# A change to a kernel

A Trainium2 kernel in raw Bass. Each change is traced through the code before it is run; then its result is given, and at the end why.

## The inputs

From the reference program:

~~~python
D_MODEL = 1024
BATCH = 1
SEQ = 512
DEPTH = 2
N_MIXERS = 2
N_RET_LAYERS = (DEPTH + 1) // 2
N_DSA_LAYERS = DEPTH // 2
D_FF = 2816
RMS_EPS = 1e-6
RET_HEADS = 4
RET_DK = D_MODEL // RET_HEADS
RET_DV = 2 * RET_DK
RET_CHUNK = 128
ROT_BASE = 10000.0
RET_IN = 2 * RET_HEADS * RET_DK + 2 * RET_HEADS * RET_DV
DSA_HEADS = 8
DSA_HEAD_DIM = D_MODEL // DSA_HEADS
DSA_Q_RANK = 256
DSA_KV_RANK = 256
IDX_HEADS = 8
IDX_DIM = 64
TOPK_MAX = 256
Q_BLOCK = 128
DSA_IN = DSA_Q_RANK + DSA_KV_RANK + IDX_DIM + IDX_HEADS
kernel_name = 'hybrid_retention_dsa_macaron'
_drawn_inputs = setup_inputs
def setup_inputs(seed: int = 0) -> dict:
    key = jax.random.key(seed)
    ks = iter(jax.random.split(key, 32))
    def w(shape, fan_in):
        return jax.random.normal(next(ks), shape, jnp.float32) * (fan_in ** -0.5)
    def gain(shape):
        return 1.0 + 0.02 * jax.random.normal(next(ks), shape, jnp.float32)
    NR, ND = N_RET_LAYERS, N_DSA_LAYERS
    return {
        'x': jax.random.normal(next(ks), (BATCH, SEQ, D_MODEL), jnp.float32),
        'norm_ffn1': gain((DEPTH, D_MODEL)),
        'w_ffn1_in': w((DEPTH, D_MODEL, 2 * D_FF), D_MODEL),
        'w_ffn1_out': w((DEPTH, D_FF, D_MODEL), D_FF),
        'norm_mix': gain((DEPTH, D_MODEL)),
        'norm_ffn2': gain((DEPTH, D_MODEL)),
        'w_ffn2_in': w((DEPTH, D_MODEL, 2 * D_FF), D_MODEL),
        'w_ffn2_out': w((DEPTH, D_FF, D_MODEL), D_FF),
        'ret_w_in': w((NR, D_MODEL, RET_IN), D_MODEL),
        'ret_w_out': w((NR, RET_HEADS * RET_DV, D_MODEL), RET_HEADS * RET_DV),
        'dsa_w_in': w((ND, D_MODEL, DSA_IN), D_MODEL),
        'dsa_q_norm': gain((ND, DSA_Q_RANK)),
        'dsa_kv_norm': gain((ND, DSA_KV_RANK)),
        'dsa_w_uq': w((ND, DSA_Q_RANK, DSA_HEADS * DSA_HEAD_DIM), DSA_Q_RANK),
        'dsa_w_qidx': w((ND, DSA_Q_RANK, IDX_HEADS * IDX_DIM), DSA_Q_RANK),
        'dsa_kidx_g': gain((ND, IDX_DIM)),
        'dsa_kidx_b': 0.02 * jax.random.normal(next(ks), (ND, IDX_DIM), jnp.float32),
        'dsa_w_uk': w((ND, DSA_KV_RANK, DSA_HEADS, DSA_HEAD_DIM), DSA_KV_RANK),
        'dsa_w_uv': w((ND, DSA_KV_RANK, DSA_HEADS, DSA_HEAD_DIM), DSA_KV_RANK),
        'dsa_w_out': w((ND, DSA_HEADS * DSA_HEAD_DIM, D_MODEL), DSA_HEADS * DSA_HEAD_DIM),
        'final_norm': gain((D_MODEL,)),
    }
def setup_inputs(seed=0):
    import zlib
    import numpy as np
    out = dict(_drawn_inputs(seed))
    spreads = {}
    factors = {'norm_ffn1': 3.043,
     'norm_ffn2': 4.071,
     'dsa_q_norm': 5.059,
     'dsa_kv_norm': 8.0,
     'dsa_kidx_g': 5.427,
     'dsa_kidx_b': 5.04,
     'final_norm': 2.95}
    for name, (base, spread) in spreads.items():
        noise = np.random.default_rng([zlib.crc32(name.encode()), seed]).standard_normal(out[name].shape)
        drawn = base * np.exp(spread * noise) if base else spread * noise
        out[name] = __import__('jax').numpy.asarray(drawn.astype(out[name].dtype))
    for name, factor in factors.items():
        out[name] = (out[name] * factor).astype(out[name].dtype)
    return out
~~~

## The kernel

This version passes the check below. Parts that the changes do not touch are left out, as marked.

~~~python
from contextlib import ExitStack
import numpy as np
import concourse.bass as bass
from concourse import mybir
P = 128
D_MODEL, SEQ, D_FF = 1024, 512, 2816
EPS = 1e-6
CHUNKS = D_MODEL // P
BLOCKS = SEQ // P
FF_TILES = D_FF // P
RET_HEADS, RET_DK, RET_DV = 4, 256, 512
ROT_BASE = 10000.0
RET_TILES = RET_HEADS * RET_DV // P
V_TILES = RET_DV // P
HEADS, HEAD_DIM = 8, 128
RANK = 256
IDX_HEADS, IDX_DIM = 8, 64
IDX_COLS = IDX_DIM + IDX_HEADS
TOP_K = min(256, SEQ // 4)
MASKED, TAKEN = -3.0e38, -3.4e38
UNSELECTED = -1.0e37
UNIT = 2048
HALF_TILES = FF_TILES // 2
OUT_UNIT = HALF_TILES * P
FFN_IN_UNITS, FFN_OUT_UNITS = FF_TILES, 2 * CHUNKS
FFN_UNITS = FFN_IN_UNITS + FFN_OUT_UNITS
RET_HEAD_UNITS = 6
RET_IN_UNITS, RET_OUT_UNITS = RET_HEADS * RET_HEAD_UNITS, CHUNKS
DSA_OUT_UNITS = 4
DSA_SIZES = [UNIT, CHUNKS * IDX_COLS, UNIT // 2, UNIT // 2, RANK // P * IDX_HEADS * IDX_DIM] \
    + [UNIT] * (3 + DSA_OUT_UNITS)
DSA_UNITS = len(DSA_SIZES)
assert DSA_UNITS % 2 == 0
SUBLAYERS = ("ffn", "ret", "ffn", "ffn", "dsa", "ffn")
UNITS_OF = {"ffn": FFN_UNITS, "ret": RET_IN_UNITS + RET_OUT_UNITS, "dsa": DSA_UNITS}
FIRST_UNIT = [sum(UNITS_OF[k] for k in SUBLAYERS[:s]) for s in range(len(SUBLAYERS) + 1)]
TILES_OF = {"ffn": FF_TILES, "ret": RET_TILES, "dsa": 0}
FIRST_TILE = [sum(TILES_OF[k] for k in SUBLAYERS[:s]) for s in range(len(SUBLAYERS) + 1)]
STATS = []
for _s, _kind in enumerate(SUBLAYERS):
    STATS.append(("norm", _s))
    if _kind == "ret":
        STATS += [("head", h) for h in range(RET_HEADS)]
STATS.append(("norm", len(SUBLAYERS)))
POOL_CHUNKS = CHUNKS // 2
FP32, FP32R = mybir.dt.float32, mybir.dt.float32r
ALU = mybir.AluOpType
ACT = mybir.ActivationFunctionType
def stat_count(which):
    return STATS.index(which) + 1
def broadcast_count(which):
    dsa = ("norm", SUBLAYERS.index("dsa"))
    return len([w for w in STATS[:stat_count(which)] if w != dsa])
def square_ops(which):
    if which == ("norm", 0):
        return 2 + 2 * POOL_CHUNKS
    return {"norm": 1 + 2 * CHUNKS, "head": V_TILES - 1}[which[0]]
def squares_before(which):
    return sum(square_ops(w) for w in STATS[:STATS.index(which)])
def hybrid_trunk_kernel(nc, x_in, w_ffn_in, w_ffn_out, w_ret_in, w_ret_out, w_dsa, w_dsa_idx,
                        gains_in, rotary_in, decay_in, out):
    with ExitStack() as ctx:
        build(nc, ctx, x_in, w_ffn_in, w_ffn_out, w_ret_in, w_ret_out, w_dsa, w_dsa_idx,
              gains_in, rotary_in, decay_in, out)
def build(nc, ctx, x_in, w_ffn_in, w_ffn_out, w_ret_in, w_ret_out, w_dsa, w_dsa_idx,
          gains_in, rotary_in, decay_in, out):
    top = (nc.sbuf_base + 63) // 64 * 64
    def place(name, width, dtype=FP32):
        nonlocal top
        t = nc.alloc_sbuf_tensor_at(name, [P, width], dtype, offset=top)
        top += (4 * width + 31) // 32 * 32
        return t
    x_res = place("x_res", CHUNKS * SEQ)
    xn_hi = place("xn_hi", CHUNKS * SEQ, FP32R)
    xn_lo = place("xn_lo", CHUNKS * SEQ, FP32R)
    w_raw = [place(f"w_raw{n}", UNIT) for n in range(2)]
    w_hi = [place(f"w_hi{n}", UNIT, FP32R) for n in range(2)]
    w_lo = [place(f"w_lo{n}", UNIT, FP32R) for n in range(2)]
    temp_at = top
    temp = place("temp", 4 * SEQ)
    r_norm = place("r_norm", SEQ)
    square = place("square", SEQ)
    square_sum = place("square_sum", SEQ)
    identity = place("identity", P)
    ones = place("ones", P)
    diagonal = place("diagonal", SEQ)
    GAINS = 7 * CHUNKS + 6
    gains = place("gains", GAINS)
    minus_half = place("minus_half", 16)
    mean_sq = place("mean_sq", BLOCKS)
    r_col = place("r_col", BLOCKS)
    head_r_col = place("head_r_col", BLOCKS)
    arena = top
    gated_hi = place("gated_hi", FF_TILES * SEQ, FP32R)
    gated_lo = place("gated_lo", FF_TILES * SEQ, FP32R)
    rot_cos = place("rot_cos", SEQ)
    rot_sin = place("rot_sin", SEQ)
    decay = place("decay", SEQ)
    after_tables = top
    top = arena
    ret_hi = place("ret_hi", RET_TILES * SEQ, FP32R)
    ret_lo = place("ret_lo", RET_TILES * SEQ, FP32R)
    q_rot = place("q_rot", 2 * SEQ)
    k_rot = place("k_rot", 2 * SEQ)
    v_tok = place("v_tok", BLOCKS * RET_DV)
    from_key = [sum(SEQ - P * i for i in range(j)) for j in range(BLOCKS + 1)]
    to_query = [sum(P * (i + 1) for i in range(b)) for b in range(BLOCKS + 1)]
    scores = place("scores", from_key[BLOCKS])
    r_head = place("r_head", SEQ)
    assert top <= arena + 8 * FF_TILES * SEQ
    top = arena
    q_heads = place("q_heads", HEADS * SEQ)
    o_hi = nc.alloc_sbuf_tensor_at("o_hi", [P, HEADS * SEQ], FP32R, offset=arena)
    k_heads = place("k_heads", HEADS * SEQ)
    v_at = top
    v_heads = place("v_heads", BLOCKS * D_MODEL)
    latents = nc.alloc_sbuf_tensor_at("latents", [P, 2 * BLOCKS * RANK], FP32, offset=v_at)
    o_lo = nc.alloc_sbuf_tensor_at("o_lo", [P, HEADS * SEQ], FP32R, offset=top)
    latent_hi = [place(f"latent_hi{n}", SEQ, FP32R) for n in range(4)]
    latent_lo = [place(f"latent_lo{n}", SEQ, FP32R) for n in range(4)]
    k_idx = place("k_idx", SEQ)
    q_idx = place("q_idx", IDX_HEADS * IDX_DIM // P * SEQ)
    idx_scores = place("idx_scores", to_query[BLOCKS])
    select_bias = place("select_bias", to_query[BLOCKS])
    probs_t = [place(f"probs_t{n}", SEQ) for n in range(3)]
    k_tok = place("k_tok", BLOCKS * IDX_DIM)
    k_twice = place("k_twice", BLOCKS * P)
    idx_w = place("idx_w", BLOCKS * IDX_HEADS)
    k_mean = place("k_mean", BLOCKS)
    sum_sq = place("sum_sq", 3 * BLOCKS)
    mean_sq3 = place("mean_sq3", 3 * BLOCKS)
    r_col3 = place("r_col3", 3 * BLOCKS)
    best8 = place("best8", 8)
    minus_max = place("minus_max", 4)
    row_sum = place("row_sum", 4)
    row_inv = place("row_inv", 4)
    bank = [ctx.enter_context(nc.psum_tensor(f"bank{n}", [P, SEQ], FP32)) for n in range(8)]
    def sem(name):
        return ctx.enter_context(nc.semaphore(name))
    x_loaded = [sem(f"x_loaded{n}") for n in range(CHUNKS // 2)]
    gains_loaded, rotary_loaded = sem("gains_loaded"), sem("rotary_loaded")
    gate0_loaded = sem("gate0_loaded")
    gate0_hi_made, gate0_lo_made = sem("gate0_hi_made"), sem("gate0_lo_made")
    x_squared, x_squares_added = sem("x_squared"), sem("x_squares_added")
    decay_loaded, decay_reloaded = sem("decay_loaded"), sem("decay_reloaded")
    raw_loaded = [sem(f"raw_loaded{n}") for n in range(2)]
    w_hi_made, w_lo_made = sem("w_hi_made"), sem("w_lo_made")
    unit_done = sem("unit_done")
    half_done = sem("half_done")
    x_updated = sem("x_updated")
    xn_hi_made, xn_lo_made = sem("xn_hi_made"), sem("xn_lo_made")
    squares_done = sem("squares_done")
    stat_done = sem("stat_done")
    mean_done = sem("mean_done")
    r_col_done = sem("r_col_done")
    diagonal_done = sem("diagonal_done")
    broadcast_done = sem("broadcast_done")
    r_ready = sem("r_ready")
    temp_filled = sem("temp_filled")
    silu_done = sem("silu_done")
    gated_done = sem("gated_done")
    gated_hi_made, gated_lo_made = sem("gated_hi_made"), sem("gated_lo_made")
    vector_step = sem("vector_step")
    rotary_scaled = sem("rotary_scaled")
    qk_done, qk_rotated = sem("qk_done"), sem("qk_rotated")
    v_scaled = sem("v_scaled")
    scores_done, scores_decayed = sem("scores_done"), sem("scores_decayed")
    ret_out_done = sem("ret_out_done")
    ret_squared = sem("ret_squared")
    consts_made = sem("consts_made")
    latents_copied, latents_squared, latents_scaled = (
        sem("latents_copied"), sem("latents_squared"), sem("latents_scaled"))
    idx_done = sem("idx_done")
    k_copied, k_centred, k_squared, k_scaled = (
        sem("k_copied"), sem("k_centred"), sem("k_squared"), sem("k_scaled"))
    mean3_done, r_col3_done = sem("mean3_done"), sem("r_col3_done")
    latents_turned, k_turned = sem("latents_turned"), sem("k_turned")
    latent_hi_made, latent_lo_made, k_idx_made = (
        sem("latent_hi_made"), sem("latent_lo_made"), sem("k_idx_made"))
    q_idx_done, q_idx_copied = sem("q_idx_done"), sem("q_idx_copied")
    dots_done, relu_done, weighted = sem("dots_done"), sem("relu_done"), sem("weighted")
    causal_done, bias_made = sem("causal_done"), sem("bias_made")
    proj_done, proj_copied = sem("proj_done"), sem("proj_copied")
    logits_done, max_done, exp_done, probs_done = (
        sem("logits_done"), sem("max_done"), sem("exp_done"), sem("probs_done"))
    probs_turned, probs_t_copied = sem("probs_turned"), sem("probs_t_copied")
    o_done, o_hi_made, o_lo_made = sem("o_done"), sem("o_hi_made"), sem("o_lo_made")
    y_done = sem("y_done")
    stored = sem("stored")
    block = ctx.enter_context(nc.Block())
    STAT_BANK = 7
    DSA_BLOCKS = range(TOP_K // P, BLOCKS)
    DOTS = [(b, hh) for b in DSA_BLOCKS for hh in range(IDX_HEADS)]
    DOT_BANKS = (4, 5, 6, 7)
    PROJ_BANKS = (0, 1, 4, 5)
    STEPS = [(b, h) for b in range(BLOCKS) for h in range(HEADS)]
    EARLY_ROUNDS, FIRST_ROUND_STEP = 2, 6
    Q_IDX_TILES = IDX_HEADS * IDX_DIM // P
    def cols(t, i, width=SEQ):
        return t[:, bass.ts(i, width)]
    def tile(t, i):
        return t[:, i * P:(i + 1) * P]
    def unit_size(u):
        for s, kind in enumerate(SUBLAYERS):
            n = u - FIRST_UNIT[s]
            if n < UNITS_OF[kind]:
                if kind == "ffn" and n >= FFN_IN_UNITS:
                    return OUT_UNIT
                return DSA_SIZES[n] if kind == "dsa" else UNIT
    def gain(norm, k):
        return gains[:, bass.ds(norm * CHUNKS + k, 1)]
    def squares_of(e):
        return cols((q_rot, k_rot)[e // 2], e % 2)
    def latent_bank(n):
        return bank[(5, 6, 2, 3)[n]]
    def scores_of(b):
        return idx_scores[:, to_query[b]:to_query[b + 1]]
    def step_bufs(i):
        keys = P * (STEPS[i][0] + 1)
        return (keys, bank[i % 3][:, :keys], cols(temp, i % 4)[:, :keys], bank[3 + i % 2][:, :keys],
                probs_t[i % 3][:, :keys], slice(i % 4, i % 4 + 1))
    def four_heads(t, q):
        part = t[:, :].rearrange("p (h t) -> p h t", h=HEADS)
        return part[:, 4 * (q % 2):4 * (q % 2) + 4, P * (q // 2):P * (q // 2 + 1)]
    def results_bank(q):
        return bank[5 + q % 3]
    @block.sync
    def _(sp):
        def load(u, source, pair=0):
            if u >= 2:
                sp.wait_ge(w_lo_made, u - 1 + 2 * pair)
            sp.dma_start(w_raw[u % 2][:, :source.shape[-1]], source).then_inc(raw_loaded[u % 2], 16)
        for s, kind in enumerate(SUBLAYERS):
            u0 = FIRST_UNIT[s]
            if kind == "ffn":
                f = SUBLAYERS[:s].count("ffn")
                first = 0
                if s == 0:
                    half = UNIT // 2
                    sp.dma_start(gains[:, :], gains_in).then_inc(gains_loaded, 16)
                    for k in range(0, CHUNKS, 2):
                        sp.dma_start(x_res[:, k * SEQ:(k + 2) * SEQ], x_in[:, k * SEQ:(k + 2) * SEQ])\
                            .then_inc(x_loaded[k // 2], 16)
                        if k == 0:
                            sp.dma_start(w_raw[0][:, :half], w_ffn_in[0][:, :half])\
                                .then_inc(gate0_loaded, 16)
                    sp.dma_start(w_raw[0][:, half:], w_ffn_in[0][:, half:]).then_inc(raw_loaded[0], 16)
                    load(1, w_ffn_in[1])
                    sp.dma_start(rot_cos[:, :], rotary_in[0]).then_inc(rotary_loaded, 16)
                    sp.dma_start(rot_sin[:, :], rotary_in[1]).then_inc(rotary_loaded, 16)
                    sp.dma_start(decay[:, :], decay_in[0]).then_inc(decay_loaded, 16)
                    first = 1
                with sp.Fori(0, FFN_IN_UNITS // 2 - first) as i:
                    for n in range(2):
                        load(u0 + 2 * first + n, w_ffn_in[2 * i + (f * FFN_IN_UNITS + 2 * first + n)], i)
                with sp.Fori(0, FFN_OUT_UNITS // 2) as i:
                    for n in range(2):
                        load(u0 + FFN_IN_UNITS + n, w_ffn_out[2 * i + (f * FFN_OUT_UNITS + n)], i)
            elif kind == "ret":
                with sp.Fori(0, RET_IN_UNITS // 2) as i:
                    for n in range(2):
                        load(u0 + n, w_ret_in[2 * i + n], i)
                with sp.Fori(0, RET_OUT_UNITS // 2) as i:
                    for n in range(2):
                        load(u0 + RET_IN_UNITS + n, w_ret_out[2 * i + n], i)
            else:
                half, idx = UNIT // 2, DSA_SIZES[1]
                sources = [w_dsa[0], w_dsa_idx[:, :idx], w_dsa[1][:, :half], w_dsa[1][:, half:],
                           w_dsa_idx[:, idx:]] + [w_dsa[n] for n in range(2, 5 + DSA_OUT_UNITS)]
                for n, source in enumerate(sources):
                    load(u0 + n, source)
        for k in range(CHUNKS):
            sp.wait_ge(y_done, k + 1)
            sp.dma_start(out[:, k, :], cols(x_res, k)).then_inc(stored, 16)
        sp.wait_ge(stored, 16 * CHUNKS)
    @block.gpsimd
    def _(pool):
        nc.gpsimd.memset(minus_half[:, :], -0.5).then_inc(consts_made, 1)
        nc.gpsimd.memset(ones[:, :], 1.0).then_inc(consts_made, 1)
        nc.gpsimd.memset(identity[:, :], 0.0).then_inc(consts_made, 1)
        pool.wait_ge(consts_made, 3)
        nc.gpsimd.affine_select(out=identity[:, :], in_=identity[:, :], compare_op=ALU.not_equal,
                                fill=1.0, base=0, pattern=[[-1, P]],
                                channel_multiplier=1).then_inc(consts_made, 1)
        def sum_norm_squares(s, chunk_ready):
            before = squares_before(("norm", s))
            nc.gpsimd.memset(square_sum[:, :], 0.0).then_inc(squares_done, 1)
            def chunk(k):
                chunk_ready(k)
                pool.wait_ge(squares_done, 2 * k + (before + 1))
                nc.gpsimd.tensor_tensor(square[:, :], cols(x_res, k), cols(x_res, k), ALU.mult)\
                    .then_inc(squares_done, 1)
                pool.wait_ge(squares_done, 2 * k + (before + 2))
                nc.gpsimd.tensor_tensor(square_sum[:, :], square_sum[:, :], square[:, :], ALU.add)\
                    .then_inc(squares_done, 1)
            if s == 0:
                for k in range(POOL_CHUNKS):
                    chunk(k)
                pool.wait_ge(x_squares_added, 2)
                pool.wait_ge(squares_done, before + 1 + 2 * POOL_CHUNKS)
                nc.gpsimd.tensor_tensor(square_sum[:, :], square_sum[:, :], cols(temp, 0), ALU.add)\
                    .then_inc(squares_done, 1)
            else:
                with pool.Fori(0, CHUNKS) as k:
                    chunk(k)
        def inverse_rms(which, to):
            pool.wait_ge(mean_done, stat_count(which))
            nc.gpsimd.tensor_tensor(to[:, :], mean_sq[:, :], minus_half[:, :BLOCKS], ALU.pow)\
                .then_inc(r_col_done, 1)
        sum_norm_squares(0, lambda k: pool.wait_ge(x_loaded[k // 2], 16))
        for s, kind in enumerate(SUBLAYERS):
            inverse_rms(("norm", s), r_col)
            if kind == "ret":
                for h in range(RET_HEADS):
                    before = squares_before(("head", h))
                    pool.wait_ge(ret_squared, V_TILES * h + 2)
                    nc.gpsimd.tensor_tensor(square_sum[:, :], squares_of(0), squares_of(1), ALU.add)\
                        .then_inc(squares_done, 1)
                    for e in range(2, V_TILES):
                        pool.wait_ge(ret_squared, V_TILES * h + e + 1)
                        pool.wait_ge(squares_done, before + e - 1)
                        nc.gpsimd.tensor_tensor(square_sum[:, :], square_sum[:, :], squares_of(e),
                                                ALU.add).then_inc(squares_done, 1)
                    if h + 1 < RET_HEADS:
                        pool.wait_ge(scores_decayed, BLOCKS * (h + 1))
                        pool.dma_start(decay[:, :], decay_in[h + 1]).then_inc(decay_reloaded, 16)
                    inverse_rms(("head", h), head_r_col)
            if kind == "dsa":
                for n, part in enumerate((slice(0, 2 * BLOCKS), slice(2 * BLOCKS, 3 * BLOCKS))):
                    pool.wait_ge(mean3_done, n + 2)
                    nc.gpsimd.tensor_tensor(r_col3[:, part], mean_sq3[:, part], minus_half[:, part],
                                            ALU.pow).then_inc(r_col3_done, 1)
                nc.gpsimd.memset(select_bias[:, :P], 0.0).then_inc(causal_done, 1)
                pool.wait_ge(causal_done, 1)
                nc.gpsimd.affine_select(out=select_bias[:, :P], in_=select_bias[:, :P],
                                        compare_op=ALU.is_ge, fill=UNSELECTED, base=0,
                                        pattern=[[-1, P]], channel_multiplier=1)\
                    .then_inc(causal_done, 1)
                for n, b in enumerate(DSA_BLOCKS):
                    pool.wait_ge(weighted, IDX_HEADS * (n + 1))
                    own = idx_scores[:, to_query[b + 1] - P:to_query[b + 1]]
                    nc.gpsimd.affine_select(out=own, in_=own, compare_op=ALU.is_ge, fill=MASKED,
                                            base=0, pattern=[[-1, P]], channel_multiplier=1)\
                        .then_inc(causal_done, 1)
            sum_norm_squares(s + 1, lambda k: pool.wait_ge(x_updated, k + (CHUNKS * s + 1)))
        inverse_rms(("norm", len(SUBLAYERS)), r_col)
    @block.scalar
    def _(act):
        copy = ACT.Copy
        def split_unit(u, pair=0):
            size = unit_size(u)
            act.wait_ge(raw_loaded[u % 2], 16 * (u // 2 + 1) + 16 * pair)
            if u >= 2:
                act.wait_ge(unit_done, u - 1 + 2 * pair)
            nc.scalar.activation(w_hi[u % 2][:, :size], w_raw[u % 2][:, :size], copy)\
                .then_inc(w_hi_made, 1)
        def stream_hi(norm, k):
            nc.scalar.activation(cols(xn_hi, k), cols(x_res, k), copy, scale=gain(norm, k))\
                .then_inc(xn_hi_made, 1)
        def copy_broadcast(which, to):
            act.wait_ge(broadcast_done, broadcast_count(which))
            nc.scalar.activation(to[:, :], bank[STAT_BANK][:, :], copy).then_inc(r_ready, 1)
        def gated_tile(count, slot, hi, index):
            gate = cols(temp, 2 * slot)
            act.wait_ge(temp_filled, count)
            nc.scalar.activation(gate, gate, ACT.Silu).then_inc(silu_done, 1)
            act.wait_ge(gated_done, count)
            nc.scalar.activation(cols(hi, index), gate, copy).then_inc(gated_hi_made, 1)
        def residual(s, d):
            act.wait_ge(x_updated, CHUNKS * s + 1 + d)
            stream_hi(s + 1, d)
        half = UNIT // 2
        act.wait_ge(gains_loaded, 16)
        for k in range(CHUNKS):
            if k % 2 == 0:
                act.wait_ge(x_loaded[k // 2], 16)
            stream_hi(0, k)
            if k == 0:
                act.wait_ge(gate0_loaded, 16)
                nc.scalar.activation(w_hi[0][:, :half], w_raw[0][:, :half], copy)\
                    .then_inc(gate0_hi_made, 1)
        act.wait_ge(raw_loaded[0], 16)
        nc.scalar.activation(w_hi[0][:, half:], w_raw[0][:, half:], copy).then_inc(w_hi_made, 1)
        for k in range(POOL_CHUNKS, CHUNKS):
            nc.scalar.activation(cols(temp, k - POOL_CHUNKS), cols(x_res, k), ACT.Square)\
                .then_inc(x_squared, 1)
        split_unit(1)
        for s, kind in enumerate(SUBLAYERS):
            u0, tile0 = FIRST_UNIT[s], FIRST_TILE[s]
            last = s == len(SUBLAYERS) - 1
            if kind == "ffn":
                def in_pair(first, pair):
                    for n in range(2):
                        step = 2 * first + n
                        split_unit(u0 + step + 2, pair)
                        if step == 0:
                            copy_broadcast(("norm", s), r_norm)
                        gated_tile(tile0 + step + 1 + 2 * pair, n, gated_hi, step + 2 * pair)
# ... lines 399 to 402 left out
                def out_tile(first, i):
                    for n in range(2):
                        if last and first == CHUNKS - 1:
                            continue
                        split_unit(u0 + FFN_IN_UNITS + 2 * first + n + 2, i)
                    if not last:
                        residual(s, first + i)
# ... lines 410 to 431 left out
                    def silu(e):
                        act.wait_ge(temp_filled, tile0 + V_TILES * h + e + 1)
                        nc.scalar.activation(cols(temp, e), cols(temp, e), ACT.Silu)\
                            .then_inc(silu_done, 1)
                    def result_hi(e):
                        n = V_TILES * h + e
                        act.wait_ge(gated_done, tile0 + n + 1)
                        nc.scalar.activation(cols(ret_hi, n), cols(temp, e), copy)\
                            .then_inc(gated_hi_made, 1)
# ... lines 441 to 459 left out
                def copy_latents(part):
                    for b in range(BLOCKS):
                        nc.scalar.activation(cols(latents, part * BLOCKS + b, RANK),
                                             bank[b][:, part * RANK:(part + 1) * RANK], copy,
                                             scale=r_col[:, b:b + 1]).then_inc(latents_copied, 1)
                def square_latents(part):
                    act.wait_ge(latents_copied, (part + 1) * BLOCKS)
                    for b in range(BLOCKS):
                        n, at = part * BLOCKS + b, 2 * part * BLOCKS + b
                        nc.scalar.activation(cols(temp, n, RANK), cols(latents, n, RANK), ACT.Square,
                                             accum_out=sum_sq[:, at:at + 1]).then_inc(latents_squared, 1)
                def latent_parts(part):
                    for n in (2 * part, 2 * part + 1):
                        act.wait_ge(latents_turned, n + 1)
                        nc.scalar.activation(latent_hi[n][:, :], latent_bank(n)[:, :], copy,
                                             scale=gains[:, 7 * CHUNKS + n:7 * CHUNKS + n + 1])\
                            .then_inc(latent_hi_made, 1)
# ... lines 477 to 526 left out
                def exps(i):
                    _, _, probs, _, _, at = step_bufs(i)
                    act.wait_ge(max_done, i + 1)
                    nc.scalar.activation(probs, probs, ACT.Exp, bias=minus_max[:, at], scale=-1.0,
                                         accum_out=row_sum[:, at]).then_inc(exp_done, 1)
                def copy_probs_t(i):
                    _, _, _, turned, to, _ = step_bufs(i)
                    act.wait_ge(probs_turned, i + 1)
                    if i >= 3:
                        act.wait_ge(o_done, i - 2)
                    nc.scalar.activation(to, turned, copy).then_inc(probs_t_copied, 1)
                def result_hi(q):
                    act.wait_ge(o_done, 4 * (q + 1))
                    nc.scalar.activation(four_heads(o_hi, q),
                                         results_bank(q)[:, :].rearrange("p (h t) -> p h t", h=4), copy)\
                        .then_inc(o_hi_made, 1)
# ... lines 543 to 557 left out
    def _(dve):
        steps = [0]
        def link(instruction):
            steps[0] += 1
            instruction.then_inc(vector_step, 1)
            dve.wait_ge(vector_step, steps[0])
        def split_unit(u, pair=0):
            size = unit_size(u)
            dve.wait_ge(w_hi_made, u + 1 + 2 * pair)
            nc.vector.tensor_tensor(w_lo[u % 2][:, :size], w_raw[u % 2][:, :size],
                                    w_hi[u % 2][:, :size].bitcast(FP32), ALU.subtract)\
                .then_inc(w_lo_made, 1)
        def stream_lo(norm, k):
            dve.wait_ge(xn_hi_made, CHUNKS * norm + 1 + k)
            nc.vector.scalar_tensor_tensor(cols(xn_lo, k), cols(x_res, k), gain(norm, k),
                                           cols(xn_hi, k).bitcast(FP32), ALU.mult, ALU.subtract)\
                .then_inc(xn_lo_made, 1)
        def mean_square(which, width):
            dve.wait_ge(stat_done, stat_count(which))
            nc.vector.tensor_scalar(mean_sq[:, :], bank[STAT_BANK][:, :BLOCKS], 1.0 / width, EPS,
                                    ALU.mult, ALU.add).then_inc(mean_done, 1)
        def spread(which, r):
            dve.wait_ge(r_col_done, stat_count(which))
            for b in range(BLOCKS):
                last = nc.vector.tensor_scalar(tile(diagonal, b), identity[:, :], r[:, b:b + 1], None,
                                               ALU.mult)
            last.then_inc(diagonal_done, 1)
        def fill_temp(slot, gate, value, factor):
            nc.vector.tensor_tensor(cols(temp, 2 * slot), gate[:, :], r_norm[:, :], ALU.mult)
            nc.vector.tensor_tensor(cols(temp, 2 * slot + 1), value[:, :], factor[:, :], ALU.mult)\
                .then_inc(temp_filled, 1)
        def gated_tile(count, slot, hi, lo, index):
            gate = cols(temp, 2 * slot)
            dve.wait_ge(silu_done, count)
            nc.vector.tensor_tensor(gate, gate, cols(temp, 2 * slot + 1), ALU.mult)\
                .then_inc(gated_done, 1)
            dve.wait_ge(gated_hi_made, count)
            nc.vector.tensor_tensor(cols(lo, index), gate, cols(hi, index).bitcast(FP32),
                                    ALU.subtract).then_inc(gated_lo_made, 1)
        def update(s, d, n, factor):
            nc.vector.scalar_tensor_tensor(cols(x_res, d), bank[4 + n][:, :], factor, cols(x_res, d),
                                           ALU.mult, ALU.add).then_inc(x_updated, 1)
# ... lines 600 to 619 left out
        for s, kind in enumerate(SUBLAYERS):
# ... lines 621 to 626 left out
                def in_pair(first, pair):
                    for n in range(2):
                        step = 2 * first + n
                        if step == 0:
                            dve.wait_ge(r_ready, broadcast_count(("norm", s)))
                        dve.wait_ge(unit_done, u0 + step + 1 + 2 * pair)
                        fill_temp(n, bank[2 * n], bank[2 * n + 1], r_norm)
                        split_unit(u0 + step + 2, pair)
                        gated_tile(tile0 + step + 1 + 2 * pair, n, gated_hi, gated_lo, step + 2 * pair)
# ... lines 636 to 639 left out
                def out_tile(d, n, pair):
                    u = u0 + FFN_IN_UNITS + 2 * d
                    at_end = last and d == CHUNKS - 1
                    if not at_end:
                        split_unit(u + 2, pair)
                    dve.wait_ge(unit_done, u + 2 + 2 * pair)
                    update(s, d + pair, n, 0.5)
                    if not at_end:
                        split_unit(u + 3, pair)
                    if not last:
                        stream_lo(s + 1, d + pair)
# ... lines 651 to 660 left out
                def rotate(to, even, odd):
                    for n, (a, b, op) in enumerate(((even, odd, ALU.subtract), (odd, even, ALU.add))):
                        nc.vector.tensor_tensor(cols(temp, 2 * n), a[:, :], rot_cos[:, :], ALU.mult)
                        link(nc.vector.tensor_tensor(cols(temp, 2 * n + 1), b[:, :], rot_sin[:, :],
                                                     ALU.mult))
                        done = nc.vector.tensor_tensor(cols(to, n), cols(temp, 2 * n),
                                                       cols(temp, 2 * n + 1), op)
                    done.then_inc(qk_rotated, 1)
# ... lines 669 to 686 left out
                    def scale_gate(e):
                        if e % 2 == 0:
                            dve.wait_ge(half_done, 2 * h + e // 2 + 1)
                        else:
                            dve.wait_ge(unit_done, u + 5 + e // 2)
                        nc.vector.tensor_tensor(cols(temp, e), bank[4 + e][:, :], r_norm[:, :], ALU.mult)\
                            .then_inc(temp_filled, 1)
                    def gate_result(e):
                        dve.wait_ge(silu_done, tile0 + V_TILES * h + e + 1)
                        steps[0] += 1
                        nc.vector.tensor_tensor(cols(temp, e), cols(temp, e), bank[e][:, :], ALU.mult)\
                            .then_inc(vector_step, 1)
                        return steps[0]
                    def norm_result(e, gated):
                        n = V_TILES * h + e
                        dve.wait_ge(vector_step, gated)
                        nc.vector.tensor_tensor(cols(temp, e), cols(temp, e), r_head[:, :], ALU.mult)\
                            .then_inc(gated_done, 1)
                        dve.wait_ge(gated_hi_made, tile0 + n + 1)
                        nc.vector.tensor_tensor(cols(ret_lo, n), cols(temp, e),
                                                cols(ret_hi, n).bitcast(FP32), ALU.subtract)\
                            .then_inc(gated_lo_made, 1)
# ... lines 709 to 724 left out
                def out_tile(d, n, pair):
                    u = u0 + RET_IN_UNITS + d
                    dve.wait_ge(unit_done, u + 1 + 2 * pair)
                    update(s, d + 2 * pair, n, 1.0)
                    split_unit(u + 2, pair)
                    stream_lo(s + 1, d + 2 * pair)
# ... lines 731 to 735 left out
            else:
                def mean_squares(part, width):
                    nc.vector.tensor_scalar(mean_sq3[:, part * BLOCKS:(part + 1) * BLOCKS],
                                            sum_sq[:, part * BLOCKS:(part + 1) * BLOCKS], 1.0 / width,
                                            EPS, ALU.mult, ALU.add).then_inc(mean3_done, 1)
                def scale_latents(part):
                    for b in range(BLOCKS):
                        at = 2 * part * BLOCKS + b
                        to = cols(latents, part * BLOCKS + b, RANK)
                        nc.vector.tensor_scalar(to, to, r_col3[:, at:at + 1], None, ALU.mult)\
                            .then_inc(latents_scaled, 1)
                def latent_parts(part):
                    for n in (2 * part, 2 * part + 1):
                        dve.wait_ge(latent_hi_made, n + 1)
                        nc.vector.scalar_tensor_tensor(latent_lo[n][:, :], latent_bank(n)[:, :],
                                                       gains[:, 7 * CHUNKS + n:7 * CHUNKS + n + 1],
                                                       latent_hi[n][:, :].bitcast(FP32), ALU.mult,
                                                       ALU.subtract).then_inc(latent_lo_made, 1)
                def choose_8(b):
                    link(nc.vector.max(best8[:, :], scores_of(b)))
                    link(nc.vector.match_replace(scores_of(b), best8[:, :], scores_of(b), TAKEN))
                def choice_to_bias(b):
                    nc.vector.tensor_scalar(select_bias[:, to_query[b]:to_query[b + 1]], scores_of(b),
                                            (MASKED + TAKEN) / 2, UNSELECTED, ALU.is_gt, ALU.mult)\
                        .then_inc(bias_made, 1)
# ... lines 761 to 812 left out
                for n, b in enumerate(DSA_BLOCKS):
                    dve.wait_ge(causal_done, n + 3)
                    for _ in range(EARLY_ROUNDS if b == last_block else TOP_K // 8):
                        choose_8(b)
                    if b != last_block:
                        choice_to_bias(b)
                        split_unit(u0 + 7 + n)
                def minimum(i):
                    b, _ = STEPS[i]
                    _, logits, probs, _, _, at = step_bufs(i)
                    if b in DSA_BLOCKS:
                        dve.wait_ge(bias_made, DSA_BLOCKS.index(b) + 1)
                    dve.wait_ge(logits_done, i + 1)
                    if i >= 4:
                        dve.wait_ge(probs_turned, i - 3)
                    nc.vector.tensor_tensor_reduce(
                        out=probs, in0=logits, in1=select_bias[:, to_query[b]:to_query[b + 1]],
                        scale=-HEAD_DIM ** -0.5, scalar=-UNSELECTED, op0=ALU.add, op1=ALU.min,
                        accum_out=minus_max[:, at]).then_inc(max_done, 1)
                def normalise(i):
                    _, _, probs, _, _, at = step_bufs(i)
                    dve.wait_ge(exp_done, i + 1)
                    link(nc.vector.reciprocal(row_inv[:, at], row_sum[:, at]))
                    nc.vector.tensor_scalar(probs, probs, row_inv[:, at], None, ALU.mult)\
                        .then_inc(probs_done, 1)
                def result_lo(q):
                    dve.wait_ge(o_hi_made, q + 1)
                    nc.vector.tensor_tensor(four_heads(o_lo, q),
                                            results_bank(q)[:, :].rearrange("p (h t) -> p h t", h=4),
                                            four_heads(o_hi, q).bitcast(FP32), ALU.subtract)\
                        .then_inc(o_lo_made, 1)
                minimum(0)
                minimum(1)
                for i in range(len(STEPS)):
                    normalise(i)
                    if i + 2 < len(STEPS):
                        minimum(i + 2)
                    rounds_done = EARLY_ROUNDS + i - FIRST_ROUND_STEP
                    if EARLY_ROUNDS <= rounds_done < TOP_K // 8:
                        choose_8(last_block)
                    elif rounds_done == TOP_K // 8:
# ... lines 854 to 879 left out
        def product(to, slot, at, hi, lo, start, stop):
            mm(to, w_hi[slot][:, at:at + P], hi, start=start, stop=False)
            mm(to, w_hi[slot][:, at:at + P], lo, start=False, stop=False)
            return mm(to, w_lo[slot][:, at:at + P], hi, start=False, stop=stop)
        def product_by_token(to, hi, lo, slot, at, width, start, stop):
            mm(to, hi, w_hi[slot][:, at:at + width], start=start, stop=False)
            mm(to, hi, w_lo[slot][:, at:at + width], start=False, stop=False)
            return mm(to, lo, w_hi[slot][:, at:at + width], start=False, stop=stop)
        def from_stream(to, slot, first_tile, ready=None):
            for k in range(CHUNKS):
                if ready is not None:
                    pe.wait_ge(xn_lo_made, ready + k + 1)
                done = product(to[:, :], slot, (first_tile + k) * P, cols(xn_hi, k), cols(xn_lo, k),
                               k == 0, k == CHUNKS - 1)
            return done
        def sum_over_features(which):
            pe.wait_ge(squares_done, squares_before(which) + square_ops(which))
            for b in range(BLOCKS):
                done = mm(bank[STAT_BANK][:, b:b + 1], tile(square_sum, b), ones[:, :1], start=True,
                          stop=True)
            done.then_inc(stat_done, 1)
        def broadcast(which):
            pe.wait_ge(diagonal_done, broadcast_count(which))
            mm(bank[STAT_BANK][:, :], ones[:, :], diagonal[:, :], start=True, stop=True)\
                .then_inc(broadcast_done, 1)
# ... lines 905 to 932 left out
                def out_tile(d, n, pair):
                    if d >= 2:
                        pe.wait_ge(x_updated, CHUNKS * s + d - 1 + pair)
                    for half in range(2):
                        pe.wait_ge(w_lo_made, u0 + FFN_IN_UNITS + 2 * d + half + 1 + 2 * pair)
                        for kk in range(HALF_TILES):
                            k = HALF_TILES * half + kk
                            if d == 0:
                                pe.wait_ge(gated_lo_made, tile0 + k + 1)
                            done = product(bank[4 + n][:, :], half, kk * P, cols(gated_hi, k),
                                           cols(gated_lo, k), k == 0, k == FF_TILES - 1)
                        done.then_inc(unit_done, 1)
# ... lines 945 to 1005 left out
                def out_tile(d, n, pair):
                    if d >= 2:
                        pe.wait_ge(x_updated, CHUNKS * s + d - 1 + pair)
                    pe.wait_ge(w_lo_made, u0 + RET_IN_UNITS + d + 1 + pair)
                    for k in range(RET_TILES):
                        if d == 0:
                            pe.wait_ge(gated_lo_made, tile0 + k + 1)
                        done = product(bank[4 + n][:, :], n, k * P, cols(ret_hi, k), cols(ret_lo, k),
                                       k == 0, k == RET_TILES - 1)
                    done.then_inc(unit_done, 1)
# ... lines 1016 to 1021 left out
                def latent_products(slot, part, k, at):
                    for b in range(BLOCKS):
                        done = product_by_token(
                            bank[b][:, part * RANK:(part + 1) * RANK], tile(xn_hi, k * BLOCKS + b),
                            tile(xn_lo, k * BLOCKS + b), slot, at, RANK, k == 0, k == CHUNKS - 1)
                    return done
                def turn_latents(part):
                    pe.wait_ge(latents_scaled, (part + 1) * BLOCKS)
                    for n in range(2):
                        for b in range(BLOCKS):
                            done = nc.tensor.transpose(tile(latent_bank(2 * part + n), b),
                                                       tile(latents, (part * BLOCKS + b) * 2 + n),
                                                       identity[:, :])
                        done.then_inc(latents_turned, 1)
# ... lines 1036 to 1105 left out
                def logits(i):
                    b, h = STEPS[i]
                    if i >= 3:
                        pe.wait_ge(max_done, i - 2)
                    mm(step_bufs(i)[1], tile(q_heads, h * BLOCKS + b),
                       k_heads[:, h * SEQ:h * SEQ + P * (b + 1)], start=True, stop=True)\
                        .then_inc(logits_done, 1)
                def turn_probs(i):
                    b, _ = STEPS[i]
                    _, _, probs, turned, _, _ = step_bufs(i)
                    pe.wait_ge(probs_done, i + 1)
                    if i >= 2:
                        pe.wait_ge(probs_t_copied, i - 1)
                    for j in range(b + 1):
                        done = nc.tensor.transpose(tile(turned, j), tile(probs, j), identity[:, :])
                    done.then_inc(probs_turned, 1)
                def results(i):
                    b, h = STEPS[i]
                    pe.wait_ge(probs_t_copied, i + 1)
                    if i % 4 == 0 and i >= 12:
                        pe.wait_ge(o_lo_made, i // 4 - 2)
                    for j in range(b + 1):
                        done = mm(tile(results_bank(i // 4), h % 4), tile(v_heads, j * HEADS + h),
                                  tile(step_bufs(i)[4], j), start=j == 0, stop=j == b)
                    done.then_inc(o_done, 1)
# ... lines 1131 to 1154 left out
def rotary_table():
    pairs = RET_DK // 2
    freq = np.float32(1.0) / np.float32(ROT_BASE) ** np.linspace(0.0, 1.0, pairs, dtype=np.float32)
    angle = (np.arange(SEQ, dtype=np.float32)[None, :] * freq.astype(np.float32)[:, None]).astype(np.float32)
    return np.stack([np.cos(angle), np.sin(angle)]).astype(np.float32)
def decay_table():
    log_gamma = np.log(1.0 - 2.0 ** (-5.0 - np.arange(RET_HEADS)))
    ahead = np.arange(SEQ)[None, :] - np.arange(P)[:, None]
    table = np.exp(np.maximum(ahead, 0)[None] * log_gamma[:, None, None]) * (ahead >= 0)[None]
    return (table * RET_DK ** -0.5).astype(np.float32)
def stationary(w):
    rows, columns = w.shape
    return w.reshape(rows // P, P, columns // P, P).transpose(2, 1, 0, 3)
def laid_out(a):
# ... lines 1169 to 1206 left out
    norms += [by_partition(np.tile(f32[n][0], 2)) for n in ("dsa_kidx_g", "dsa_kidx_b")]
# ... lines 1208 to 1220 left out
def kernel(**inputs):
    import concourse.bacc as bacc
    from concourse.bass_utils import run_bass_kernel_spmd
    nc = bacc.Bacc("TRN2", target_bir_lowering=False, num_devices=1)
    arrays = {k: np.ascontiguousarray(v) for k, v in laid_out(inputs).items()}
    args = {k: nc.dram_tensor(k, v.shape, mybir.dt.from_np(v.dtype), kind="ExternalInput").ap()
            for k, v in arrays.items()}
    out = nc.dram_tensor("out", (P, CHUNKS, SEQ), FP32, kind="ExternalOutput").ap()
    hybrid_trunk_kernel(nc, *args.values(), out)
    result = run_bass_kernel_spmd(nc, [arrays], core_ids=[0]).results[0]["out"]
    return np.ascontiguousarray(result.transpose(2, 1, 0).reshape(1, SEQ, D_MODEL))
~~~

## The check

Each version is built for the chip and then run in the instruction-level simulator with its race detector on. The run must end, and the outputs must be finite and agree with the reference within bounds. A version can fail by a data race, a semaphore race, a deadlock, NaN or inf, wrong values, a read of memory that it has not written, or a refusal by the build. The simulator fills memory that was never written with NaN and refuses most reads of bytes that still belong to an earlier tile. The race detector takes semaphore waits and drains, with what follows from them, as order. Queue order serves between TensorE's matmuls and transposes, except in the row-tile case below; on another engine it does not order a compute instruction's write after an earlier compute instruction's read, whatever the distance. It also counts as data races, when nothing orders them, two engines on one PSUM bank and 32-partition quadrant, reads included; two matmuls from different row tiles of one tiling mode into one bank and quadrant; and two Pool instructions in which different Q7 cores both read or both write the same 16 partitions, the cores being counted from each operand's start partition. A wait on an engine's compute instruction covers its earlier compute instructions. Most reads of SBUF or PSUM bytes last written under another tensor's name are refused, padding included.

## Change 1, to the kernel above

~~~diff
--- before.py
+++ after.py
@@ -194,7 +194,7 @@
     DOT_BANKS = (4, 5, 6, 7)
     PROJ_BANKS = (0, 1, 4, 5)
     STEPS = [(b, h) for b in range(BLOCKS) for h in range(HEADS)]
-    EARLY_ROUNDS, FIRST_ROUND_STEP = 2, 6
+    EARLY_ROUNDS, FIRST_ROUND_STEP = 2, 8
     Q_IDX_TILES = IDX_HEADS * IDX_DIM // P
     def cols(t, i, width=SEQ):
         return t[:, bass.ts(i, width)]
~~~

### Trace

1. The diff has one hunk. It changes `FIRST_ROUND_STEP` from 6 to 8 and keeps `EARLY_ROUNDS` at 2. The printed use is in the VectorE loop over `STEPS`: `rounds_done = EARLY_ROUNDS + i - FIRST_ROUND_STEP`. It touches the schedule of `choose_8(last_block)` (`best8`, `idx_scores`, `vector_step`) and of the branch `elif rounds_done == TOP_K // 8:`, hence `select_bias` and `bias_made`. No shape, buffer size, PSUM bank or semaphore allocation changes.

2. Constants. `TOP_K = min(256, SEQ // 4)` = min(256, 128) = 128, so `TOP_K // 8` = 16. `DSA_BLOCKS = range(TOP_K // P, BLOCKS)` = range(1, 4), that is blocks 1, 2, 3. `STEPS` has 4 x 8 = 32 entries; block 0 is i = 0..7, block 1 is 8..15, block 2 is 16..23, block 3 is 24..31. `last_block` is set in left-out lines; the special case in the loop over `DSA_BLOCKS` fits block 3, the last of them.

3. Rounds before the step loop. `for _ in range(EARLY_ROUNDS if b == last_block else TOP_K // 8): choose_8(b)` gives blocks 1 and 2 sixteen rounds each and then `choice_to_bias(b)`, each ending `.then_inc(bias_made, 1)`. Block 3 gets two rounds and no bias. `bias_made` is therefore 2 when the step loop begins.

4. Is the number of rounds for block 3 still sixteen? The condition `EARLY_ROUNDS <= rounds_done < TOP_K // 8` needs 2 <= i - 6 < 16, so i = 8..21, fourteen rounds. With the two early ones that is 16. Before the change the range was i = 6..19, also fourteen. The count is closed by that inequality. Each round keeps its two `link` calls, whose `steps[0]` counter follows emission order, so the `vector_step` targets stay consistent.

5. Where does the branch after the rounds fall? `rounds_done == 16` needs i - 6 = 16, so i = 22; before the change it was i = 20. The body of the `elif` is left out. Its printed position, once sixteen rounds are finished, makes it the place for block 3's `choice_to_bias`, the only printed function that increments `bias_made`.

6. Who needs that bias, and when? `minimum(i)` holds `if b in DSA_BLOCKS: dve.wait_ge(bias_made, DSA_BLOCKS.index(b) + 1)`. For block 1 the target is 1, for block 2 it is 2, for block 3 it is 3. The loop body in order is `normalise(i)`, then `if i + 2 < len(STEPS): minimum(i + 2)`, then the rounds test.

7. First trip, i = 0: `normalise(0)`, `minimum(2)` in block 0 with no bias wait, `rounds_done` = -6, neither branch. At i = 6: `minimum(8)` waits for `bias_made` >= 1, already met at 2; `rounds_done` = 0, nothing. At i = 8: `minimum(10)`, then the first late round. At i = 14: `minimum(16)` waits for 2, met. At i = 21: `minimum(23)`, block 2, target 2, met, then the sixteenth round.

8. Trip i = 22: `normalise(22)`, then 24 < 32, so `minimum(24)`. `STEPS[24]` is (3, 0), so VectorE waits for `bias_made` >= 3. Can anything else deliver the third increment? The increment sits on the `tensor_scalar` in `choice_to_bias`, issued by `nc.vector`. Block 3's rounds ended only at the bottom of i = 21, and the `elif` at i = 22 stands after `minimum(24)` in the same instruction stream. The wait blocks that stream before the instruction that would satisfy it. In the earlier schedule the branch at i = 20 came two trips before this wait.

9. Does another engine break the wait? GpSimd writes `select_bias[:, :P]` for block 0 only and increments `causal_done`, not `bias_made`. No printed ScalarE or TensorE line touches `bias_made`. With VectorE stopped, `max_done` does not reach 25, so `exps(24)` on ScalarE waits, and `y_done` for sync's stores cannot follow. The stall spreads to all engines.

10. Other effects. The rounds write only `best8` and block 3's `idx_scores`, which no step of blocks 1 or 2 reads. Shifting them two steps adds no cross-engine access in printed lines.

11. Weighing: the self-wait on `bias_made` at i = 22 occurs on every schedule and no race precedes it in the printed code. The unseen part is the `elif` body, but no position inside it precedes `minimum(24)`. The forecast is a deadlock on VectorE.

Verdict before the run: it deadlocks (chance of passing: 3 in 100).

### Result

The version deadlocked.

~~~text
DeadlockException: Deadlock detected!
simulate(): machine quiescent with 7 timeline(s) still parked — deadlock:
  Core 0: DVE waits for an instruction of its own.
  The program has branches, so an instruction said to be still to come may never run.
  Core 0: DVE is stuck at I-3422 (EventSemaphore, just before kernel.py:828): bias_made (Sem165) is 2 and must be >= 3. DVE I-3424 (TensorScalarPtr, kernel.py:758) would add 1, but comes 3 instructions after this wait, on the same engine.
  Core 0: SP is stuck at I-375 (DMACopy, kernel.py:232): w_lo_made (Sem116) is 155 and must be >= 156. DVE I-3434 (TensorTensor, kernel.py:567) would add 1, but comes 9 instructions after I-3422, where DVE is stuck; 16 more instructions would add to it.
  Core 0: ACT is stuck at I-1717 (Activation, kernel.py:530): max_done (Sem169) is 24 and must be >= 25. DVE I-8780 (ISA, kernel.py:828) would add 1, but comes 2 instructions after I-3422, where DVE is stuck; 7 more instructions would add to it.
  Core 0: PE is stuck at I-7727 (EventSemaphore, just before kernel.py:1120): probs_done (Sem171) is 23 and must be >= 24. DVE I-3428 (TensorScalarPtr, kernel.py:836) would add 1, but comes 5 instructions after I-3422, where DVE is stuck; 8 more instructions would add to it.
  Core 0: PL is stuck at I-8666 (FusedRegOps, just before kernel.py:291): x_updated (Sem119) is 32 and must be >= 33. DVE I-3498 (TensorScalarPtr, kernel.py:598) would add 1, but comes 47 instructions after I-3422, where DVE is stuck; 11 more instructions would add to it.
~~~

## Trying a fix

Step 8 found this fault: DVE waits for bias_made (Sem165) >= 3 at 2, ahead of minimum(24), while its own I-3424 at kernel.py:758 comes 3 instructions later. A repair must finish sixteen rounds before trip 22; four early rounds do so and keep the later start.

~~~diff
--- before.py
+++ after.py
@@ -195,5 +195,5 @@
     PROJ_BANKS = (0, 1, 4, 5)
     STEPS = [(b, h) for b in range(BLOCKS) for h in range(HEADS)]
-    EARLY_ROUNDS, FIRST_ROUND_STEP = 2, 8
+    EARLY_ROUNDS, FIRST_ROUND_STEP = 4, 8
     Q_IDX_TILES = IDX_HEADS * IDX_DIM // P
     def cols(t, i, width=SEQ):
~~~

With 4 and 8, `rounds_done` is i - 4: late rounds run at i = 8..19, twelve of them, and four early ones make sixteen. The `elif` fires at i = 20, as in the passing kernel, two trips before `minimum(24)`. The early rounds still follow the `causal_done` wait and keep their links. The remaining risk is a left-out line that depends on two early rounds; none printed does. Chance of passing: 95 in 100.

The patched version passed the check.

The run confirms that block 3's bias is now issued in time; the patched version was not run on a chip. The try put the need wrongly: the failing version also finished its sixteen rounds before trip 22, at the bottom of i = 21. What a repair must do is issue the `bias_made` increment before the wait in `minimum(24)`. It cures the fault by issuing the bias before its wait, adds no semaphore, and keeps the first late round at i = 8. It gives up two of the fourteen rounds interleaved with the steps, which now run before the loop. By the same arithmetic three early rounds would put the branch at i = 21, also early enough (not run).

## Why change 1 failed

A wait cannot be met by a later instruction of the same in-order stream; this comes from the code and the message. The Trainium skill's PSUM page calls the VectorE queue strict FIFO, so a chip would hang too (not run). Before the change the branch at i = 20 put the increment ahead of the wait in `minimum(24)`, and nothing else kept that order.

The trace in hindsight. The forecast was right, and step 8 decided it. Recounted, the late rounds at i = 8..21, the branch at i = 22 and the earlier branch at i = 20 all hold. The message's `max_done` of 24 fits `minimum(0)` to `minimum(23)`, and its `probs_done` of 23 fits `normalise(0)` to `normalise(22)`.

Steps 2 and 5 leaned on left-out lines, that `last_block` is block 3 and that the branch holds its `choice_to_bias`. The message settles that the increment comes from an instruction of `choice_to_bias` after the wait. It names only that VectorE instruction as one that would raise `bias_made`, which agrees with step 9.

To carry over. When a change shifts work interleaved into a software-pipelined loop, compute the trip at which its last signal is issued and compare it with the first trip that waits for it, counting the lookahead (here `i + 2`) and the order inside the body on the same engine.
